# A change to a kernel

A Trainium2 kernel in raw Bass. Each change is traced through the code before it is run; then its result is given, and at the end why.

## The inputs

From the reference program:

~~~python
D_MODEL = 1024
BATCH = 1
SEQ = 512
DEPTH = 2
RMS_EPS = 1e-6
L2_EPS = 1e-6
CHUNK = 64
CONV_K = 4
GDN_HEADS = 4
GDN_DK = 128
GDN_DV = 128
HGRN_HEADS = 4
HGRN_DK = 128
HGRN_DV = 128
RET_HEADS = 4
RET_DK = D_MODEL // RET_HEADS
RET_DV = 2 * RET_DK
ROPE_BASE = 10000.0
N_GROUPS = 4
EXPERTS_PER_GROUP = 4
N_EXPERTS = N_GROUPS * EXPERTS_PER_GROUP
D_EXPERT = 256
TOP_K_INNER = 2
N_EVEN = (DEPTH + 1) // 2
N_ODD = DEPTH // 2
GDN_QK_W = GDN_HEADS * GDN_DK
GDN_V_W = GDN_HEADS * GDN_DV
GDN_CONV_W = 2 * GDN_QK_W + GDN_V_W
HGRN_K_W = HGRN_HEADS * HGRN_DK
HGRN_V_W = HGRN_HEADS * HGRN_DV
EVEN_SPLITS = (GDN_CONV_W, GDN_V_W, GDN_HEADS, GDN_HEADS, HGRN_K_W, HGRN_K_W, HGRN_V_W, HGRN_V_W)
EVEN_IN = sum(EVEN_SPLITS)
EVEN_MIX_W = GDN_V_W + HGRN_V_W
RET_QK_W = RET_HEADS * RET_DK
RET_V_W = RET_HEADS * RET_DV
ODD_SPLITS = (RET_QK_W, RET_QK_W, RET_V_W, RET_V_W)
ODD_IN = sum(ODD_SPLITS)
ODD_MIX_W = RET_V_W
kernel_name = 'hybrid_gdn_hgrn2_retnet_hmoe'
def setup_inputs(seed: int = 0) -> dict:
    key = jax.random.key(seed)
    ks = jax.random.split(key, 24)
    f32 = jnp.float32
    def normal(k, shape, scale):
        return scale * jax.random.normal(k, shape, f32)
    def gain(k, shape):
        return 1.0 + 0.02 * jax.random.normal(k, shape, f32)
    dt = jnp.exp(jax.random.uniform(ks[6], (N_EVEN, GDN_HEADS), f32, math.log(1e-3), math.log(1e-1)))
    return {
        'x': normal(ks[0], (BATCH, SEQ, D_MODEL), 1.0),
        'norm_mix_w': gain(ks[1], (DEPTH, D_MODEL)),
        'norm_ffn_w': gain(ks[2], (DEPTH, D_MODEL)),
        'even_w_in': normal(ks[3], (N_EVEN, D_MODEL, EVEN_IN), D_MODEL ** -0.5),
        'gdn_conv_w': normal(ks[4], (N_EVEN, CONV_K, GDN_CONV_W), CONV_K ** -0.5),
        'gdn_a_log': jnp.log(jax.random.uniform(ks[5], (N_EVEN, GDN_HEADS), f32, 1.0, 16.0)),
        'gdn_dt_bias': dt + jnp.log(-jnp.expm1(-dt)),
        'gdn_norm_w': gain(ks[7], (N_EVEN, GDN_DV)),
        'hgrn_lb_logits': normal(ks[8], (DEPTH + 1, HGRN_K_W), 0.1),
        'hgrn_norm_w': gain(ks[9], (N_EVEN, HGRN_DV)),
        'even_w_out': normal(ks[10], (N_EVEN, EVEN_MIX_W, D_MODEL), EVEN_MIX_W ** -0.5),
        'odd_w_in': normal(ks[11], (N_ODD, D_MODEL, ODD_IN), D_MODEL ** -0.5),
        'ret_norm_w': gain(ks[12], (N_ODD, RET_DV)),
        'odd_w_out': normal(ks[13], (N_ODD, ODD_MIX_W, D_MODEL), ODD_MIX_W ** -0.5),
        'router_c_w': normal(ks[14], (DEPTH, D_MODEL, N_GROUPS), D_MODEL ** -0.5),
        'router_c_b': normal(ks[15], (DEPTH, N_GROUPS), 0.01),
        'router_f_w': normal(ks[16], (DEPTH, D_MODEL, N_EXPERTS), D_MODEL ** -0.5),
        'router_f_b': normal(ks[17], (DEPTH, N_EXPERTS), 0.01),
        'moe_w_gate_up': normal(ks[18], (DEPTH, N_EXPERTS, D_MODEL, 2 * D_EXPERT), D_MODEL ** -0.5),
        'moe_w_down': normal(ks[19], (DEPTH, N_EXPERTS, D_EXPERT, D_MODEL), D_EXPERT ** -0.5),
        'final_norm_w': gain(ks[20], (D_MODEL,)),
    }
def setup_inputs(seed=0):
    import zlib
    import numpy as np
    out = dict(_drawn_inputs(seed))
    spreads = {}
    factors = {'hgrn_lb_logits': 8.0,
     'ret_norm_w': 4.38,
     'router_c_b': 4.778,
     'router_f_b': 4.415,
     'final_norm_w': 2.957}
    for name, (base, spread) in spreads.items():
        noise = np.random.default_rng([zlib.crc32(name.encode()), seed]).standard_normal(out[name].shape)
        drawn = base * np.exp(spread * noise) if base else spread * noise
        out[name] = jnp.asarray(drawn.astype(out[name].dtype))
    for name, factor in factors.items():
        out[name] = (out[name] * factor).astype(out[name].dtype)
    return out
~~~

## The kernel

This version passes the check below. Parts that the changes do not touch are left out, as marked.

~~~python
from contextlib import ExitStack
import concourse.bass as bass
from concourse import mybir
import numpy as np
F32 = mybir.dt.float32
F32R = mybir.dt.float32r
I32 = mybir.dt.int32
I8 = mybir.dt.int8
BF16 = mybir.dt.bfloat16
U32 = mybir.dt.uint32
ALU = mybir.AluOpType
ACT = mybir.ActivationFunctionType
AX = mybir.AxisListType
P = 128
SEQ = 512
DM = 1024
NT = SEQ // P
KD = DM // P
NH = 4
# ... lines 20 to 24 left out
NE = 16
NG = 4
EPG = 4
# ... lines 28 to 33 left out
SLOT_TILES = NE + 7
EMPTY = 4096.0
LEVELS = (1, 2, 4, 8, 16, 32)
DVE_LO = range(26, 36)
# ... lines 38 to 47 left out
MOE_PIECE = (4 * 10, 4 * 26 + 6 * NE)
# ... lines 49 to 65 left out
def dve_splits_at(step):
    k = step[0]
    if k == "part" and step[1] == 7:
        at = splits_at(step) if step[3][0] > 0 else {0: [first_piece(7) + 2], 1: [first_piece(7) + 3]}.get(step[2], [])
    elif k == "piece" or k == "part" and step[3][0] == 0:
        at = [first_piece(step[1]) + step[2] + 2]
    else:
        at = []
    return [i for i in at if i in DVE_LO]
def raw_slot(i):
    for m in MOE_PIECE:
# ... lines 77 to 88 left out
def rot_index(db):
    return [b for b, (_, w, _) in enumerate(BLOCKS) if isinstance(w, tuple) and w[0] in ("rq", "rk")].index(db)
def rotary(i):
    if any(m <= i < m + 6 * NE for m in MOE_PIECE):
        return False
    which = BLOCKS[i // 4 if i < MOE_PIECE[0] else (i - 6 * NE) // 4][1]
    return isinstance(which, tuple) and which[0] in ("rq", "rk")
def evac_engine(db):
    kind, which, _ = BLOCKS[db]
    return "dve" if kind.endswith("out") or isinstance(which, tuple) and which[0] != "rg" else "act"
def evac_count(db, t):
    return 4 * sum(evac_engine(b) == evac_engine(db) for b in range(db)) + t + 1
# ... lines 101 to 107 stand in the diff
    return {0: (0,), 1: (1, 2), 3: (3, 4), 5: (5, 6)}.get(c, ())
def schedule():
    s = [("norm", 0)]
# ... lines 111 to 115 left out
    def part(db, kp, *ts):
        return ("part", db, kp, ts)
# ... lines 118 to 129 left out
    s += [part(4, 0, 2, 3), ("X", 0), ("X", 1), part(4, 1, 0, 1), ("M", 0), ("M", 1)]
# ... lines 131 to 236 left out
def build(nc, a, out):
    ctx = ExitStack()
    with ctx:
# ... lines 240 to 248 left out
        X = sb("x", [P, NT, DM])
        HTH = sb("hT_hi", [P, KD, SEQ], F32R)
        HTL = sb("hT_lo", [P, KD, SEQ], F32R)
# ... lines 252 to 256 left out
        small = sb("small", [P, 420])
# ... lines 258 to 266 left out
        idx = sb("slot_rows", [P, 2, SLOT_TILES], I32)
        cur = sb("cur_rows", [P, 4], U32)
        eid = sb("overflow_expert", [1, 8], I32)
        ps = ctx.enter_context(nc.psum_tensor("ps", [P, 8, 512], F32))
        def reg(off, n):
            return ar[:, off:off + n]
        def rounded(off, n):
            return ar_r[:, off:off + n]
        def v3(ap, k):
            return ap.rearrange("p (k n) -> p k n", k=k)
        ss = small[:, 0:4]
        ms = small[:, 4:8]
        rs = small[:, 8:12]
        mhalf, phalf = small[:, 12:28], small[:, 28:44]
        onec = small[:, 412:413]
# ... lines 282 to 318 left out
        def by_group(n):
# ... lines 320 to 359 left out
        def hrow(T):
            return reg(4096 + 1024 * T if T < 2 else 9216 + 1024 * (T - 2), 1024)
        def wb(n):
            return ps[:, 0:2, :].rearrange("p b n -> p (b n)") if n == 0 else reg(6144, 1024)
# ... lines 364 to 376 left out
        def s_(name):
            if name not in SEM:
                SEM[name] = sem(name)
            return SEM[name]
# ... lines 381 to 460 left out
        class Line:
# ... lines 462 to 471 left out
            def read(self, ins, name):
                assert SIDE[SIDE_AT[name]][1] == self.who, name
                assert SIDE_READ[name] == self.reads + 1, (name, SIDE_READ[name], self.reads)
                self.reads += 1
                self(ins, tile_read[self.who])
        def bc_h(ap, n=P):
            return ap.unsqueeze(2).broadcast_to([ap.shape[0], 4, n])
        def bc_m(ap, n=4):
            return ap.unsqueeze(1).broadcast_to([ap.shape[0], n, ap.shape[1]])
        def halves(ap, s):
            pair = ap.rearrange("p x (b u) -> p x b u", u=2 * s)
            return pair[:, :, :, 0:s], pair[:, :, :, s:2 * s]
        def level_made(n, pr):
            return 2 * n + pr + 1
        def cols(T, w=P):
            return slice(T * w, T * w + w)
        def mm3(dst, lh, ll, rh, rl, first, last):
            nc.tensor.matmul(dst, lh, rh, start=first, stop=False)
# ... lines 490 to 499 left out
        RO = 12288
        def bf(off, n):
            return reg(off, n // 2).bitcast(BF16)
        Lst = reg(RO, 128)
        Lst_b, ones_b = bf(RO + 128, 128), bf(RO + 192, 128)
        lg = v3(reg(RO + 256, 80), 4)
# ... lines 506 to 516 stand in the diff
        above = v3(reg(RO + 1064, 48), NE)
        ovc, ovx, onesrow = (reg(RO + 1112 + 18 * n, NE + 1) for n in range(3))
        ovt = reg(RO + 1166, NE)
        slotf = reg(RO + 1182, 8)
        slots_u, slotA, slotB = (reg(RO + n, 8).bitcast(U32) for n in (1190, 1198, 2554))
        rw = v3(reg(RO + 1206, 160), 8)
        iotas = reg(RO + 1366, 43 + SLOT_TILES + P)
# ... lines 524 to 530 stand in the diff
        hotB = v3(bf(RO + 1868, 8 * P), 8)
# ... lines 532 to 537 stand in the diff
        nw = reg(RO + 2554 + 8, KD)
        w12 = small[:, 404:412]
        def overflow_flag(eng, l):
# ... lines 541 to 558 left out
        def _(sp):
            def load_x(T):
                sp.dma_start(X[:, T, :], a["x"][0].rearrange("(T p) d -> T p d", p=P)[T]).then_inc(s_(f"x_loaded{T}"), 16)
# ... lines 562 to 604 left out
            after = MOE_PIECE[0] + 6 * NE
# ... lines 606 to 621 left out
        def _(pool):
            L = Line(pool, "pool")
            def lo(i):
                if i >= NPIECE or lo_by_dve(i):
                    return
                pool.wait_ge(hi_done, i + 1)
                wait_spl_free(pool, i)
                pool.tensor_tensor(columns_of(i, wl[:, i % NSPL, :, :]), raw_columns(i), columns_of(i, wh[:, i % NSPL, :, :]).bitcast(F32),
                                   ALU.subtract).then_inc(lo_pool, 1)
            def first_lo(n):
                if n == 0:
                    for i in range(3):
                        lo(i)
            def rsqrt(dst, src, n, ready, count, on):
                pool.wait_ge(ready, count)
                pool.tensor_tensor(dst, src, mhalf[:, 0:n], ALU.pow).then_inc(on, 1)
            def norm_scale(n, T):
                pool.wait_ge(s_("norm_ss"), 4 * n + T + 1)
                L(pool.tensor_scalar(ms[:, T:T + 1], ss[:, T:T + 1], EPS, None, ALU.add))
                pool.tensor_tensor(rs[:, T:T + 1], ms[:, T:T + 1], mhalf[:, 0:1], ALU.pow).then_inc(s_("norm_r"), 1)
            def carry():
                pool.tensor_tensor(gate_cell[:, :], mhalf[:, 0:1], mhalf[:, 0:1], ALU.add)
            def moe(l):
                m = MOE_PIECE[l]
                last_row = pool.to_reg(SEQ - 1)
                last_pair_row = pool.to_reg(2 * SEQ - 1)
                pool.wait_ge(s_("rows_known"), l + 1)
# ... lines 649 to 651 left out
                def gather(par):
                    pool.indirect_dma_start(out=xg[:, par, :], out_offset=None, in_=hs_dram[l],
                                            in_offset=bass.IndirectOffsetOnAxis(ap=idx[:, 0, par:par + 1].bitcast(U32), axis=0),
# ... lines 655 to 660 stand in the diff
                    col = it * 2 + (2 + par)
                    col = slice(col, col + 1) if isinstance(col, int) else bass.ds(col, 1)
                    pool.tensor_copy(cur[:, par:par + 1], idx[:, 0, col].bitcast(U32)).then_inc(G, 1)
# ... lines 664 to 667 left out
                def scatter(it, par, g):
                    col = it * 2 + par
                    col = slice(col, col + 1) if isinstance(col, int) else bass.ds(col, 1)
                    pool.tensor_copy(cur[:, 2 + par:3 + par], idx[:, 1, col].bitcast(U32)).then_inc(G, 1)
                    pool.wait_ge(G, g)
# ... lines 673 to 680 left out
                for par in range(2):
                    gather_ahead(0, par)
                    pool.wait_ge(G, 32 * l + par + 1)
                    gather_now(0, par)
                def two_experts(it):
                    for par in range(2):
                        gather_ahead(it + 1, par)
                        pool.wait_ge(G, it * 4 + (32 * l + 2 * par + 3))
# ... lines 689 to 731 left out
            for step in SCHEDULE:
                if step[0] in ("piece", "part", "rows"):
                    for i in splits_at(step):
                        lo(i)
# ... lines 736 to 739 left out
                elif step[0] == "outnorm":
                    lo(first_piece(step[2]) + 5)
# ... lines 742 to 749 left out
                elif step[0] == "onorm":
                    w, Ts = step[1:]
                    n = len(Ts)
                    rsqrt(ors[:, 4 * Ts[0]:4 * Ts[0] + 4 * n], oss[:, 4 * Ts[0]:4 * Ts[0] + 4 * n], 4 * n, s_("o_ms"),
                          onorm_count(w, Ts), s_("o_r"))
                elif step[0] == "evac" and BLOCKS[step[1]][1] and isinstance(BLOCKS[step[1]][1], tuple) and BLOCKS[step[1]][1][0] == "rg":
# ... lines 756 to 762 stand in the diff
            A = Line(act, "act")
            dense_reads = [0]
            def hi(i):
# ... lines 766 to 773 left out
            def consts():
                act.wait_ge(s_("consts_loaded"), 16 * 10)
                A(act.activation(wba_h[:, :, :], wba_raw, ACT.Copy), s_("consts_split"))
                act.wait_ge(s_("lb_args"), 1)
                A(act.activation(lbt[:, 0:12], lbt[:, 0:12], ACT.Exp), s_("consts_split"))
            def square(n, T):
                act.wait_ge(*x_ready(n, T))
                A(act.activation(squares(n), X[:, T, :], ACT.Square, scale=DM ** -0.5, accum_out=ss[:, T:T + 1]), s_("norm_ss"))
            def transposed(n, T):
                for g in range(2):
                    name = ("hT", n, T, g)
                    tile_is_ready(act, name)
                    A(act.activation(HTH[:, 4 * g:4 * g + 4, cols(T)], v3(tile(name), 4), ACT.Copy), s_("hT_hi_made"))
# ... lines 787 to 806 left out
            def outnorm(l, db):
                n = 2 * l + 1
                def store(T):
                    if T < NT - 1:
                        act.wait_ge(s_("h_ready"), h_count(n, T))
                    act.dma_start(hs_dram[l].rearrange("(T p) d -> T p d", p=P)[T], hrow(T)).then_inc(s_(f"h_stored{T // 2}"), 16)
# ... lines 813 to 823 left out
                act.wait_ge(s_("norm_w_applied"), 2 * l + 2)
                act.wait_ge(s_("norm_r"), 4 * n + NT)
# ... lines 826 to 828 left out
            def load_wb(n):
                act.dma_start(wb(n), NORM_W[n].rearrange("(a n) -> a n", a=1).broadcast_to([P, DM])).then_inc(s_("wb_loaded"), 16)
# ... lines 831 to 898 left out
            def evac(db, ts_=tuple(range(4))):
# ... lines 900 to 944 left out
                elif kind == "odd_in":
                    nm, h = which
                    if nm in ("rq", "rk"):
                        half_of = rq_half if nm == "rq" else rk_half
                        for hh in range(2):
                            for c in range(2):
                                act.wait_ge(s_("rot_full"), 4 * rot_index(db) + 2 * hh + c + 1)
                                A(act.activation(half_of(hh, c, 0), rot_temp(hh, c), ACT.Copy), s_("rot_hi"))
                    elif nm == "rv":
                        if h > 0:
                            tile_is_ready(act, ("ro", h - 1, NT - 1))
                        for t in range(4):
                            src = dense_tile(db, t)
                            A(act.activation(rv_half(t, 0), src, ACT.Copy), s_("rv_hi"))
                    else:
                        act.wait_ge(s_("rot_ready"), 4 * (h // 2) + 4)
                        for t in range(4):
# ... lines 962 to 965 left out
                            A(act.activation(gt[:, t % 2, :], src, ACT.Silu), rd)
            def ro(h):
                for T in range(NT):
                    name = ("ro", h, T)
                    tile_is_ready(act, name)
                    A(act.activation(Y1[:, T, h * RDV:(h + 1) * RDV], tile(name), ACT.Copy))
                    if T == 0 and h > 0:
                        act.wait_ge(s_("ro_r"), h)
                    A.read(act.activation(tile(name), tile(name), ACT.Square, accum_out=oss[:, T:T + 1]), name)
            def moe(l):
                m = MOE_PIECE[l]
                act.wait_ge(s_("r_cexp"), l + 1)
# ... lines 978 to 983 stand in the diff
                    act.activation(sg[:, par, :], ps[:, par, 0:FE], ACT.Silu).then_inc(s_("silu_done"), 1)
                xT_hi(l, 0, 0)
                hi(m + 4)
# ... lines 987 to 1027 left out
                with act.If(n > 0):
                    with act.Fori(0, 7) as j:
# ... lines 1030 to 1033 left out
                        act.activation(sg[:, 0, :], ps[:, 0, 0:FE], ACT.Silu).then_inc(s_(f"ov_silu{l}"), 1)
# ... lines 1035 to 1049 left out
            for step in SCHEDULE:
# ... lines 1051 to 1081 left out
                elif k == "X":
# ... lines 1083 to 1099 left out
                elif k == "evac":
                    if step[1] in (8, 24):
# ... lines 1102 to 1104 left out
                        for dst, src in ((Lst, a["c_Lst"]), (iotas, a["c_iota"]),
                                         (bias[:, 0:4], a["router_c_b"][l].rearrange("(a n) -> a n", a=1).broadcast_to([P, 4])),
                                         (bias[:, 4:20], a["router_f_b"][l].rearrange("(a n) -> a n", a=1).broadcast_to([P, NE])),
# ... lines 1108 to 1114 stand in the diff
                        evac(step[1])
                elif k == "yT":
                    yT(*step[1:])
# ... lines 1118 to 1124 left out
                elif k == "moe":
                    hi(MOE_PIECE[step[1]] + 3)
                    moe(step[1])
        @block.vector
        def _(dve):
            D = Line(dve, "dve")
            tt, ts, stt = dve.tensor_tensor, dve.tensor_scalar, dve.scalar_tensor_tensor
# ... lines 1132 to 1153 left out
            def norm(n):
# ... lines 1155 to 1162 left out
                for T in range(NT):
# ... lines 1164 to 1168 left out
                    dve.wait_ge(s_("norm_r"), 4 * n + T + 1)
# ... lines 1170 to 1176 left out
            def scaled(l, T):
                n = 2 * l + 1
                dve.wait_ge(s_("norm_r"), 4 * n + T + 1)
                D(stt(hrow(T), X[:, T, :], rs[:, T:T + 1], wb(n), ALU.mult, ALU.mult), s_("h_ready"))
            def outnorm(l, db):
                c0 = BLOCKS[db][2]
                def add(T):
                    dve.wait_ge(dense_ready, 4 * db + T + 1)
                    x = X[:, T, c0:c0 + 512]
# ... lines 1186 to 1188 left out
                D(tt(rw, rw, nw.unsqueeze(2).broadcast_to([P, KD, 20]), ALU.mult), s_("norm_w_applied"))
                D(dve.tensor_copy(Lst_b, Lst))
                D(dve.memset(ones_b, 1.0))
                D(dve.memset(onesrow, 1.0))
                D(dve.memset(ovc[:, 0:1], 0.0))
                D(dve.memset(any80[:, 64:80], 0.0))
# ... lines 1195 to 1197 left out
                add(1)
                dve.wait_ge(s_("wb_loaded"), 16 * (2 * l + 1))
                scaled(l, 0)
# ... lines 1201 to 1211 stand in the diff
                    dve.wait_ge(s_("hT_hi_made"), hT_hi_count(nm))
                    hi, lo = (x[:, 4 * g:4 * g + 4, cols(T)] for x in ((HTH2, HTL2) if name[0:3] == ("yT", 1, 0) else (HTH, HTL)))
                    if name[0:2] == ("yT", 0):
                        D.read(stt(lo, v3(tile(nm), 4), head_w[:, g:g + 1], hi.bitcast(F32), ALU.mult, ALU.subtract), nm)
                    else:
                        D.read(tt(lo, v3(tile(nm), 4), hi.bitcast(F32), ALU.subtract), nm)
            def gate_inputs():
                tile_is_ready(dve, "ba_tok")
                t = v3(tile("ba_tok")[:, 0:64], 8)
                for n in range(2):
                    D(tt(v3(zsp, 8)[half(n), :, :], t[half(n), :, 4 + 2 * n:6 + 2 * n], bc_m(dtb[half(n), 2 * n:2 * n + 2], 8), ALU.add))
                D(dve.tensor_copy(v3(beta, 8)[half(0), :, :], t[half(0), :, 0:2]))
                D.read(dve.tensor_copy(v3(beta, 8)[half(1), :, :], t[half(1), :, 2:4]), "ba_tok")
                D(ts(spt, zsp, -1.0, None, ALU.mult))
                D(tt(esp, zsp, spt, ALU.max), s_("z_ready"))
            def bc_b(ap, n=CH):
                return ap.unsqueeze(2).broadcast_to([P, ap.shape[1], n])
            def of(g, n=8):
                return slice(n * g, n * g + n)
            def q_sums():
                tile_is_ready(dve, "nq")
                D.read(ts(qss, tile("nq")[:, 0:16], EPS, None, ALU.add), "nq")
# ... lines 1234 to 1300 left out
                    tile_is_ready(dve, ("so", c))
# ... lines 1302 to 1317 left out
            def oscale(w, Ts):
                dve.wait_ge(s_("o_r"), onorm_count(w, Ts))
# ... lines 1320 to 1328 left out
            def of_pair(ap, pr):
# ... lines 1330 to 1365 left out
            def lo(i):
                dve.wait_ge(hi_done, i + 1)
                wait_spl_free(dve, i)
                tt(wl[:, i % NSPL, :, :], raw_at(i), wh[:, i % NSPL, :, :].bitcast(F32), ALU.subtract).then_inc(lo_dve, 1)
            def dense_read_by_act(db, t):
                dve.wait_ge(dense_read["act"], evac_count(db, t))
            def evac(db, ts_=tuple(range(4))):
# ... lines 1373 to 1418 left out
                elif kind == "odd_in" and which[0] == "rv":
                    for t in range(4):
                        dve.wait_ge(s_("rv_hi"), 4 * which[1] + t + 1)
                        D(tt(rv_half(t, 1), ps[:, t, :], rv_half(t, 0).bitcast(F32), ALU.subtract), dense_read["dve"])
                elif kind == "odd_in" and which[0] == "rg":
                    h = which[1]
                    dve.wait_ge(s_("ro_r"), h + 1)
                    for t in range(4):
                        dense_read_by_act(db, t)
                        y = Y1[:, t, h * RDV:(h + 1) * RDV]
                        D(stt(y, y, ors[:, t:t + 1], gt[:, t % 2, :], ALU.mult, ALU.mult))
                        D(tt(y, y, rnw, ALU.mult), s_("g_used"))
                elif kind.endswith("out"):
                    for t in range(4):
                        dve.wait_ge(dense_ready, 4 * db + t + 1)
                        x = X[:, t, c0:c0 + 512]
                        D(tt(x, x, ps[:, t, :], ALU.add), dense_read["dve"])
            def score(h):
# ... lines 1437 to 1439 left out
                for J in range(NT):
# ... lines 1441 to 1443 left out
                    D(tt(hi, sc, DH[:, 0:n], ALU.mult))
                    D(tt(t, sc, DH[:, 0:n], ALU.mult))
                    D.read(tt(rat_half(J, 1), t, hi.bitcast(F32), ALU.subtract), ("sc", h, J))
# ... lines 1447 to 1497 stand in the diff
                D(tt(slotv, slotv, over, ALU.add))
                D(tt(sl8, oh, slotv.unsqueeze(2).broadcast_to([P, 4, 2, NE]), ALU.mult))
                D(dve.tensor_reduce(slotf, sl8.rearrange("p T j e -> p (T j) e"), AX.X, ALU.add))
                D(dve.tensor_copy(slots_u, slotf))
            def overflow_hot():
                n7 = SLOT_TILES - NE
# ... lines 1504 to 1511 stand in the diff
            def overflow_rows(l):
                dve.wait_ge(s_("r_rows"), 2 * l + 2)
                slot_rows(over_at, slice(NE, SLOT_TILES), None)
                D(tt(v3(cmp7, 7), bc_m(ovx[:, 1:NE + 1], 7), iota8[:, 0:7].unsqueeze(2).broadcast_to([P, 7, 16]), ALU.is_le))
                D(dve.tensor_reduce(eidf[:, 0:7], v3(cmp7, 7), AX.X, ALU.add))
                D(ts(eidf[:, 0:7], eidf[:, 0:7], float(NE - 1), None, ALU.min))
                D(dve.tensor_copy(eidf[:, 7:8], ovx[:, NE:NE + 1]))
                D(dve.tensor_copy(eid[:, :], eidf[0:1, :]), s_("slots_known"))
            def pair_weights(l):
                dve.wait_ge(s_("r_exp"), 2 * l + 2)
                D(dve.tensor_reduce(gp, r_a, AX.X, ALU.add))
                D(ts(mx, ed, 1.0, None, ALU.add))
                D(tt(gp, gp, mx, ALU.mult))
                w = v3(w12, 4)
                D(dve.reciprocal(w[:, :, 0], gp))
                D(tt(w[:, :, 1], w[:, :, 0], ed, ALU.mult))
            def xT_lo(l, e, par):
                for g in range(2):
                    dve.wait_ge(s_("xT_hi"), e * 2 + (32 * l + g + 1))
                    tt(HTL[:, 2 * par + g, :], ps[:, 4 + g, :], HTH[:, 2 * par + g, :].bitcast(F32), ALU.subtract).then_inc(s_("xT_lo"), 1)
            def moe(l):
                m = MOE_PIECE[l]
                route(l)
                def lo_in(n, it=0):
                    dve.wait_ge(hi_done, it * 12 + (n + 1))
                    tt(wl[:, n % NSPL, :, :], raw_at(in_turn(n, it)), wh[:, n % NSPL, :, :].bitcast(F32),
                       ALU.subtract).then_inc(lo_dve, 1)
                def gated(E, par):
# ... lines 1540 to 1547 stand in the diff
                lo_in(m + 5)
                xT_lo(l, 1, 1)
                lo_in(m + 6)
# ... lines 1551 to 1553 left out
                def expert(it, par):
# ... lines 1555 to 1558 left out
                    tt(HTL[:, 4 + par, 0:256], ps[:, 6, 0:256], HTH[:, 4 + par, 0:256].bitcast(F32), ALU.subtract)\
                        .then_inc(s_("aT_lo"), 1)
                    if not last or par == 0:
                        for j in (3, 4, 5, 6):
                            lo_in(b + j, it)
# ... lines 1564 to 1566 left out
                        lo_in(b + 7, it)
                        if not last:
                            lo_in(b + 8, it)
# ... lines 1570 to 1582 left out
            dve.memset(onec, 1.0).then_inc(s_("one_row_set"), 1)
# ... lines 1584 to 1651 left out
        def _(pe):
            mm = nc.tensor.matmul
# ... lines 1654 to 1687 left out
            def rawT(l, half, T):
                pe.wait_ge(dense_read["dve"], evac_count((8, 24)[l] + half, T))
                t = open_tile(("xT", l, half, T))
                for j in range(4):
                    c = 512 * half + P * j
                    ins = tr(t[:, cols(j)], X[:, T, c:c + P], ident[:, :])
                done(ins)
            def outnorm(l, db):
# ... lines 1696 to 1709 left out
                def logits(T, halves_of_row=(0, 1)):
                    for hf in halves_of_row:
                        if hf == 1:
# ... lines 1713 to 1719 stand in the diff
                rawT(l, 1, 0)
                finish(2)
                tile_is_read(pe, ("xT", l, 0, NT - 1))
                pe.wait_ge(s_("norm_w_applied"), 2 * l + 1)
                logits(0)
                rawT(l, 1, 1)
                finish(3, (2,))
# ... lines 1727 to 1736 stand in the diff
                        pe.wait_ge(s_("z_used"), 4 + T + 1)
                    else:
                        pe.wait_ge(s_("g_used"), 4 * (2 * kh + 1) + T + 1)
# ... lines 1740 to 1752 left out
            def ba_by_token():
                tile_is_read(pe, "ba")
                t = open_tile("ba_tok")
                for c in range(NC):
                    for n in range(2):
                        ins = mm(t[half(n), 8 * c:8 * c + 8], baT[:, CH * c:CH * c + CH], ident[0:8, 0:8], start=True, stop=True)
# ... lines 1759 to 1779 left out
            def piece(db, kp, part=tuple(range(NT))):
# ... lines 1781 to 1788 left out
                for t in part:
# ... lines 1790 to 1792 left out
                    for k2 in range(2):
                        k = 2 * kp + k2
                        first, last = kp == 0 and k2 == 0, kp == 3 and k2 == 1
# ... lines 1796 to 1887 left out
                tile_is_read(pe, ("X", g))
# ... lines 1889 to 1931 left out
                t = open_tile(("so", c))
# ... lines 1933 to 2029 left out
            def warm(n):
                for _ in range(n):
                    mm(ps[:, 3, :], HTH[:, 7, 0:P], HTH[:, 6, :], start=True, stop=True)
            def slots_to_rows(dst, token, nobody, hot):
                mm(dst, ones_b, nobody, start=True, stop=False)
                for n in range(8):
                    if n % 4 == 0:
                        pe.wait_ge(s_("r_hot"), hot + n // 4 + 1)
                    ins = mm(dst, hotB[:, n, :], token[:, n, :], start=False, stop=n == 7)
                return ins
            def moe(l):
# ... lines 2041 to 2057 stand in the diff
                    return n % NSPL
                def gate_up(par, j, n, it=0):
                    sl = split_ready(n, it)
# ... lines 2061 to 2068 left out
                warm(4)
# ... lines 2070 to 2077 left out
                pe.wait_ge(s_("r_hot"), 4 * l + 4)
                slots_to_rows(over_at, hotO, empty[:, 2 * NE - SLOT_TILES:SLOT_TILES], 4 * l + 2).then_inc(s_("r_rows"), 1)
# ... lines 2080 to 2207 left out
def shape_constants():
    i = np.arange(P)
    same = i[:, None] // CH == i[None, :] // CH
    c = {"c_ident": np.eye(P), "c_U": same & (i[:, None] <= i[None, :])}
    row, col = i[:, None] % CH, np.arange(CH)[None, :]
    b16 = row // 16 == col // 16
    c["c_gm"] = np.stack([row <= col, b16 & (row < col), ~b16 & (row < col), row > col, row == col], 1)
    c["c_Lst"] = i[:, None] < i[None, :]
# ... lines 2216 to 2222 stand in the diff
    f = np.float32
    inv = f(1.0) / (f(10000.0) ** np.linspace(0.0, 1.0, RDK // 2, dtype=f))
    ang = (np.arange(SEQ, dtype=f)[None, :] * inv.astype(f)[:, None]).astype(f).astype(np.float64)
    c["c_cos"], c["c_sin"] = np.cos(ang), np.sin(ang)
    lg = np.log(1.0 - 2.0 ** (-5.0 - np.arange(NH)))
    rel = np.arange(SEQ)[None, :] - i[:, None]
    c["c_decay"] = np.where(rel >= 0, np.exp(np.maximum(rel, 0) * lg[:, None, None]), 0.0) * RDK ** -0.5
    c = {k: np.ascontiguousarray(v, dtype=np.float32) for k, v in c.items()}
    j, i = np.arange(CH // 2)[None, :], i[:, None] % CH
    lv = [(i // (2 * s) == j // s) & (i % (2 * s) < s) for s in LEVELS]
    c["c_lv"] = np.ascontiguousarray(np.stack(lv, 1), dtype=np.float32)
# ... lines 2234 to 2237 left out
def kernel(**inputs):
# ... lines 2239 to 2242 left out
    for name, v in [(n, inputs[n]) for n in _INS] + sorted(shape_constants().items()):
        v = np.ascontiguousarray(v)
# ... lines 2245 to 2250 left out
~~~

## The check

Each version is built for the chip and then run in the instruction-level simulator with its race detector on. The run must end, and the outputs must be finite and agree with the reference within bounds. A version can fail by a data race, a semaphore race, a deadlock, NaN or inf, wrong values, a read of memory that it has not written, or a refusal by the build. The simulator fills memory that was never written with NaN and refuses most reads of bytes that still belong to an earlier tile.

## Change 1, to the kernel above

~~~diff
--- before.py
+++ after.py
@@ -101,7 +101,7 @@
 def h_count(n, T):
     return sum(NT - (m in (1, 3)) for m in range(n)) + T + 1
 def lo_by_dve(i):
-    return i in DVE_LO or any(m + 2 <= i < m + 6 * NE for m in MOE_PIECE)
+    return i in DVE_LO or any(m + 4 <= i < m + 6 * NE for m in MOE_PIECE)
 def lo_count(i):
     return sum(lo_by_dve(j) == lo_by_dve(i) for j in range(i + 1)) + 4 * lo_by_dve(i)
 def states_of(c):
@@ -506,11 +506,10 @@
         bias = reg(RO + 336, 20)
         any80 = bf(RO + 356, 80)
         cd = v3(reg(RO + 400, 16), 4)
-        ckey = v3(reg(RO + 416, 16), 4)
-        other = v3(reg(RO + 432, 16), 4)
         r_a = v3(reg(RO + 448, 16), 4)
-        mx, kmax, gp, ed, m1, m2 = (reg(RO + 464 + 4 * n, 4) for n in range(6))
-        fm, fd, fkey = (v3(reg(RO + 488 + 64 * n, 64), 4) for n in range(3))
+        mx, gp, ed = (reg(RO + 464 + 4 * n, 4) for n in range(3))
+        top = v3(reg(RO + 476, 8), 4)
+        ahead, rank, ranked = reg(RO + 2576, 160), reg(RO + 2736, 80), reg(RO + 2816, 64)
         oh = reg(RO + 680, 128).rearrange("p (T j e) -> p T j e", T=4, j=2)
         sl8 = reg(RO + 808, 128).rearrange("p (T j e) -> p T j e", T=4, j=2)
         over, slotv = (v3(reg(RO + 936 + 64 * n, 64), 4) for n in range(2))
@@ -524,7 +523,7 @@
         iota8, offs16, limits, past16 = iotas[:, 0:8], iotas[:, 8:24], iotas[:, 24:27], iotas[:, 27:43]
         iotaA, iotaB = iotas[:, 43:43 + SLOT_TILES], iotas[:, 43 + SLOT_TILES:43 + SLOT_TILES + P]
         tokv = reg(RO + 1560, 16)
-        first = reg(RO + 1576, NE)
+        beaten_by = reg(RO + 1576, NE)
         hitA = v3(bf(RO + 1592, 8 * (SLOT_TILES - NE)), 8)
         hotA = v3(bf(RO + 1684, 16 * NE), 8)
         hotO = v3(bf(RO + 1812, 16 * (SLOT_TILES - NE)), 8)
@@ -532,6 +531,7 @@
         empty = bf(RO + 2500, 2 * NE)
         logits_at = ps[:, 0:2, 0:40].rearrange("p b (t c) -> p t b c", t=2)
         rows_at, over_at = ps[:, 2, 0:2 * NE], ps[:, 7, P:P + 2 * (SLOT_TILES - NE)]
+        place_at = ps[:, 2, 64:144]
         rowf = reg(RO + 2530, SLOT_TILES)
         eidf = reg(RO + 2380, 8)
         cmp7 = reg(RO + 2388, 112)
@@ -655,6 +655,8 @@
                                             bounds_check=last_row, oob_is_err=False).then_inc(s_(f"xg_loaded{par}"), 16)
                 gather(0)
                 gather(1)
+                lo(m + 2)
+                lo(m + 3)
                 G = s_("pool_moe")
                 def gather_ahead(it, par):
                     pool.wait_ge(s_("xT_ready"), it * 4 + (32 * l + 2 * par + 2))
@@ -756,7 +758,6 @@
                     h = BLOCKS[step[1]][1][1]
                     rsqrt(ors[:, 0:4], oss[:, 0:4], 4, s_("ro_ms"), h + 1, s_("ro_r"))
                 elif step[0] == "moe":
-                    lo(MOE_PIECE[step[1]] + 3)
                     moe(step[1])
         @block.scalar
         def _(act):
@@ -978,6 +979,7 @@
                 A(act.activation(r_a, cd, ACT.Exp), s_("r_exp"))
                 act.wait_ge(s_("r_eexp"), l + 1)
                 A(act.activation(ed, ed, ACT.Exp), s_("r_exp"))
+                A(act.activation(small[:, 414:415], onec, ACT.Silu))
                 used = s_("moe_used")
                 def silu(E, par, count):
                     act.wait_ge(used, count)
@@ -1108,7 +1110,7 @@
                                          (rw[:, :, 0:4], a["router_c_w"][l].rearrange("(k p) c -> p k c", p=P)),
                                          (rw[:, :, 4:20], a["router_f_w"][l].rearrange("(k p) c -> p k c", p=P)),
                                          (nw, a["norm_ffn_w"][l].rearrange("(k p) -> p k", p=P)),
-                                         (tokv, a["c_tok"]), (first, a["c_first"])):
+                                         (tokv, a["c_tok"]), (beaten_by, a["c_beat"])):
                             with nc.allow_non_contiguous_dma(reason="one value of a norm weight per partition and block"):
                                 act.dma_start(dst, src).then_inc(s_("router_loaded"), 16)
                     if not BLOCKS[step[1]][0].endswith("out"):
@@ -1201,11 +1203,13 @@
                 add(2)
                 scaled(l, 1)
                 scaled(l, 2)
+                ranks(l, 0)
                 add(3)
+                D(tt(hrow(NT - 1), X[:, NT - 1, :], wb(2 * l + 1), ALU.mult), s_("norm_w_applied"))
                 name = ("xT", l, 1, NT - 1)
                 tile_is_ready(dve, name)
                 D.read(dve.tensor_copy(hTf[:, 4:8, cols(NT - 1)], v3(tile(name), 4)), name)
-                D(tt(hrow(NT - 1), X[:, NT - 1, :], wb(2 * l + 1), ALU.mult), s_("norm_w_applied"))
+                slots(l, 0)
             def lo_tiles(name, T):
                 for g in range(2):
                     nm = name + (g,)
@@ -1447,51 +1451,55 @@
             def ro(h):
                 tile_is_read(dve, ("ro", h, NT - 1))
                 D(ts(oss[:, 0:4], oss[:, 0:4], 1.0 / RDV, EPS, ALU.mult, ALU.add), s_("ro_ms"))
+            def ranks(l, G):
+                Ts = slice(2 * G, 2 * G + 2)
+                dve.wait_ge(s_("norm_r"), 4 * (2 * l + 1) + 2 * G + 2)
+                dve.wait_ge(s_("r_logits"), 2 * l + G + 1)
+                D(tt(lg[:, Ts, :], logits_at[:, G, :, :], rs[:, Ts].unsqueeze(2).broadcast_to([P, 2, 20]), ALU.mult))
+                D(tt(lg[:, Ts, :], lg[:, Ts, :], bc_m(bias, 2), ALU.add))
+                of4 = reg(RO + 256, 80)[:, 40 * G:40 * G + 40].rearrange("p (g e) -> p g e", e=4)
+                D(tt(ahead.rearrange("p (g i j) -> p g i j", i=4, j=4), of4.unsqueeze(2).broadcast_to([P, 10, 4, 4]),
+                     of4.unsqueeze(3).broadcast_to([P, 10, 4, 4]), ALU.subtract))
+                D(tt(v3(ahead, 10), v3(ahead, 10), bc_m(beaten_by, 10), ALU.is_gt))
+                D(dve.tensor_reduce(rank[:, 40 * G:40 * G + 40], v3(ahead, 40), AX.X, ALU.add))
+                r = v3(rank, 4)[:, Ts, :]
+                by_group = r[:, :, 0:4].unsqueeze(3).broadcast_to([P, 2, 4, 4])
+                among = v3(ranked, 4)[:, Ts, :]
+                D(stt(among.rearrange("p T (g e) -> p T g e", g=4), by_group, 8.0, r[:, :, 4:20].rearrange("p T (g e) -> p T g e", g=4), ALU.mult, ALU.add))
+                D(ts(any80[:, 32 * G:32 * G + 32], ranked[:, 32 * G:32 * G + 32], 1.0, None, ALU.is_le), s_("r_any"))
+                D(tt(oh[:, Ts, :, :], among.unsqueeze(2).broadcast_to([P, 2, 2, NE]),
+                     iota8[:, 0:2].unsqueeze(1).unsqueeze(3).broadcast_to([P, 2, 2, NE]), ALU.is_equal))
+            def slots(l, G):
+                Ts, n = slice(2 * G, 2 * G + 2), slice(4 * G, 4 * G + 4)
+                dve.wait_ge(s_("r_pos"), 2 * l + G + 1)
+                at = v3(place_at[:, 0:64], 4)[:, Ts, :]
+                D(tt(sl8[:, Ts, :, :], oh[:, Ts, :, :], at.unsqueeze(2).broadcast_to([P, 2, 2, NE]), ALU.mult))
+                D(dve.tensor_reduce(slotf[:, n], sl8[:, Ts, :, :].rearrange("p T j e -> p (T j) e"), AX.X, ALU.add))
+                D(tt(hotA[:, n, :].rearrange("p n (j e) -> p n j e", j=2),
+                     oh[:, Ts, :, :].rearrange("p T j e -> p (T j) e").unsqueeze(2).broadcast_to([P, 4, 2, NE]),
+                     tokv.rearrange("p (j n) -> p n j", j=2)[:, n, :].unsqueeze(3).broadcast_to([P, 4, 2, NE]), ALU.mult))
+                D(tt(hotB[:, n, :], iotaB.unsqueeze(1).broadcast_to([P, 4, P]), slotf[:, n].unsqueeze(2).broadcast_to([P, 4, P]), ALU.is_equal),
+                  s_("r_hot"))
             def route(l):
-                dve.wait_ge(s_("norm_r"), 4 * (2 * l + 1) + NT)
-                dve.wait_ge(s_("r_logits"), l + 1)
-                by_bank = lg.rearrange("p (t b) c -> p t b c", b=2)
-                D(tt(by_bank, logits_at, rs.rearrange("p (t b) -> p t b", b=2).unsqueeze(3).broadcast_to([P, 2, 2, 20]), ALU.mult))
-                D(tt(lg, lg, bc_m(bias), ALU.add))
-                c, f = lg[:, :, 0:4], lg[:, :, 4:20]
-                D(dve.tensor_reduce(mx, c, AX.X, ALU.max))
-                D(tt(cd, c, bc_h(mx, 4), ALU.subtract), s_("r_cexp"))
-                D(stt(ckey, cd, 0.0, bc_m(first[:, NE - 4:NE]), ALU.is_equal, ALU.mult))
-                D(dve.tensor_reduce(kmax, ckey, AX.X, ALU.max))
-                D(tt(other, ckey, bc_h(kmax, 4), ALU.is_lt))
-                D(stt(fm.rearrange("p T (g e) -> p T g e", g=4), other.unsqueeze(3).broadcast_to([P, 4, 4, 4]), -1e30,
-                      f.rearrange("p T (g e) -> p T g e", g=4), ALU.mult, ALU.add))
-                for j, m in enumerate((m1, m2)):
-                    D(dve.tensor_reduce(m, fm, AX.X, ALU.max))
-                    D(tt(fd, fm, bc_h(m, NE), ALU.subtract))
-                    D(stt(fkey, fd, 0.0, bc_m(first), ALU.is_equal, ALU.mult))
-                    D(dve.tensor_reduce(kmax, fkey, AX.X, ALU.max))
-                    D(tt(oh[:, :, j, :], fkey, bc_h(kmax, NE), ALU.is_equal))
-                    if j == 0:
-                        D(stt(fm, oh[:, :, 0, :], -2e30, fm, ALU.mult, ALU.add))
-                D(tt(v3(any80[:, 0:64], 4), oh[:, :, 0, :], oh[:, :, 1, :], ALU.add), s_("r_any"))
-                D(tt(ed, m2, m1, ALU.subtract), s_("r_eexp"))
-                for j in range(2):
-                    c, of_pair = slice(NE * j, NE * (j + 1)), tokv[:, 8 * j:8 * j + 8]
-                    D(tt(hotA[:, :, c], oh.rearrange("p T j e -> p (T j) e"), of_pair.unsqueeze(2).broadcast_to([P, 8, NE]), ALU.mult))
-                dve.wait_ge(s_("r_pos"), l + 1)
-                at, count = v3(ps[:, 7, 0:64], 4), ps[:, 7, 64:80]
-                D(tt(sl8, oh, at.unsqueeze(2).broadcast_to([P, 4, 2, NE]), ALU.mult))
-                D(dve.tensor_reduce(slotf, sl8.rearrange("p T j e -> p (T j) e"), AX.X, ALU.add))
-                for n in (0, 4):
-                    D(tt(hotB[:, n:n + 4, :], iotaB.unsqueeze(1).broadcast_to([P, 4, P]),
-                         slotf[:, n:n + 4].unsqueeze(2).broadcast_to([P, 4, P]), ALU.is_equal), s_("r_hot"))
+                ranks(l, 1)
+                slots(l, 1)
+                dve.wait_ge(s_("r_rows"), 2 * l + 1)
+                slot_rows(rows_at, slice(0, NE), s_("rows_known"))
+                D(dve.tensor_reduce(mx, lg[:, :, 0:4], AX.X, ALU.max))
+                D(tt(cd, lg[:, :, 0:4], bc_h(mx, 4), ALU.subtract), s_("r_cexp"))
+                D(tt(sl8, oh, lg[:, :, 4:20].unsqueeze(2).broadcast_to([P, 4, 2, NE]), ALU.mult))
+                D(dve.tensor_reduce(top, sl8, AX.X, ALU.add))
+                D(tt(ed, top[:, :, 1], top[:, :, 0], ALU.subtract), s_("r_eexp"))
+                count = place_at[:, 64:80]
                 D(tt(above, count.unsqueeze(2).broadcast_to([P, NE, 3]), limits.unsqueeze(1).broadcast_to([P, NE, 3]), ALU.is_gt))
                 D(dve.tensor_reduce(ovc[:, 1:NE + 1], above, AX.X, ALU.add))
                 D(dve.tensor_tensor_scan(ovx, onesrow, ovc, 0.0, ALU.mult, ALU.add))
-                dve.wait_ge(s_("r_rows"), 2 * l + 1)
-                slot_rows(rows_at, slice(0, NE), s_("rows_known"))
             def slot_rows(found, c, on):
                 D(dve.tensor_reduce(rowf[:, c], v3(found, 2).rearrange("p j n -> p n j"), AX.X, ALU.add))
                 D(dve.tensor_copy(idx[:, 1, c], rowf[:, c]))
                 D(ts(idx[:, 0, c], idx[:, 1, c], 1, None, ALU.logical_shift_right), on)
             def overflow_slots(l):
-                at = v3(ps[:, 7, 0:64], 4)
+                at = v3(place_at[:, 0:64], 4)
                 D(stt(ovt, ovx[:, 0:NE], 128.0, past16, ALU.mult, ALU.add))
                 D(stt(over, at, 128.0, bc_m(ovt), ALU.is_ge, ALU.mult))
                 D(tt(slotv, at, bc_m(offs16), ALU.add))
@@ -1504,8 +1512,8 @@
                 D(ts(slotB, slots_u, P - 1, None, ALU.bitwise_and))
                 D(ts(slotA, slots_u, 7, None, ALU.logical_shift_right))
                 D(tt(hitA, iotaA[:, NE:SLOT_TILES].unsqueeze(1).broadcast_to([P, 8, n7]), slotA.unsqueeze(2).broadcast_to([P, 8, n7]), ALU.is_equal))
-                for j in range(2):
-                    D(tt(hotO[:, :, n7 * j:n7 * (j + 1)], hitA, tokv[:, 8 * j:8 * j + 8].unsqueeze(2).broadcast_to([P, 8, n7]), ALU.mult))
+                D(tt(hotO.rearrange("p n (j e) -> p n j e", j=2), hitA.unsqueeze(2).broadcast_to([P, 8, 2, n7]),
+                     tokv.rearrange("p (j n) -> p n j", j=2).unsqueeze(3).broadcast_to([P, 8, 2, n7]), ALU.mult))
                 for n in (0, 4):
                     D(tt(hotB[:, n:n + 4, :], iotaB.unsqueeze(1).broadcast_to([P, 4, P]),
                          slotB[:, n:n + 4].unsqueeze(2).broadcast_to([P, 4, P]), ALU.is_equal), s_("r_hot"))
@@ -1540,8 +1548,6 @@
                     dve.wait_ge(s_("silu_done"), E + 1)
                     tt(aact[:, par, :], sg[:, par, :], ps[:, par, FE:2 * FE], ALU.mult).then_inc(s_("act_done"), 1)
                 overflow_slots(l)
-                lo_in(m + 2)
-                lo_in(m + 3)
                 overflow_hot()
                 xT_lo(l, 0, 0)
                 lo_in(m + 4)
@@ -1713,7 +1719,7 @@
                             tile_is_read(pe, ("xT", l, 1, T))
                         for k in range(4 * hf, 4 * hf + 4):
                             ins = mm(logits_at[:, T // 2, T % 2, :], hTf[:, k, cols(T)], rw[:, k, :], start=k == 0, stop=k == KD - 1)
-                    if T == NT - 1 and halves_of_row[-1] == 1:
+                    if T in (1, NT - 1) and halves_of_row[-1] == 1:
                         ins.then_inc(s_("r_logits"), 1)
                 finish(0)
                 finish(1)
@@ -1727,10 +1733,22 @@
                 logits(1)
                 rawT(l, 1, 2)
                 finish(3, (3,))
+                places(l, 0)
                 logits(3, (0,))
+                rawT(l, 1, 3)
                 logits(2)
-                rawT(l, 1, 3)
                 logits(3, (1,))
+            def places(l, G):
+                c = slice(32 * G, 32 + 48 * G)
+                pe.wait_ge(s_("r_any"), 2 * l + G + 1)
+                mm(place_at[:, c], Lst_b, any80[:, c], start=True, stop=False)
+                for T in range(2 * G + 1 + G):
+                    first = max(2 * G, T + 1)
+                    after = slice(NE * first, c.stop)
+                    n = (c.stop - NE * first) // NE
+                    held = any80[:, NE * T:NE * T + NE].unsqueeze(1).broadcast_to([P, n, NE])
+                    ins = mm(v3(place_at[:, after], n), ones_b, held, start=False, stop=T == 2 * G + G)
+                ins.then_inc(s_("r_pos"), 1)
             def yT(l, kh, Ts):
                 for T in Ts:
                     if l == 0:
@@ -2041,17 +2059,12 @@
                 m = MOE_PIECE[l]
                 for t in range(4):
                     tile_is_read(pe, SIDE[SIDE_AT[("xT", l, 1, NT - 1)] - t][0])
-                pe.wait_ge(s_("r_any"), l + 1)
-                mm(ps[:, 7, 0:80], Lst_b, any80, start=True, stop=False)
-                for T in range(NT):
-                    held = any80[:, NE * T:NE * T + NE].unsqueeze(1).broadcast_to([P, NT - T, NE])
-                    ins = mm(v3(ps[:, 7, NE * (T + 1):80], NT - T), ones_b, held, start=False, stop=T == NT - 1)
-                ins.then_inc(s_("r_pos"), 1)
+                places(l, 1)
                 slots_to_rows(rows_at, hotA, empty, 4 * l).then_inc(s_("r_rows"), 1)
-                warm(14)
+                warm(10)
                 def split_ready(n, it):
                     pe.wait_ge(hi_done, it * 12 + (n + 1))
-                    if n < m + 2:
+                    if n < m + 4:
                         pe.wait_ge(lo_pool, lo_count(n))
                     else:
                         pe.wait_ge(lo_dve, it * 12 + lo_count(n))
@@ -2216,7 +2229,8 @@
     T, j = np.arange(NT), np.arange(2)
     pair_row, tile_row = 2 * i[:, None, None] + 0 * T[None, :, None] + j, 2 * P * T[None, :, None] - EMPTY + 0 * (i[:, None, None] + j)
     c["c_tok"] = np.concatenate([pair_row.reshape(P, 8), tile_row.reshape(P, 8)], 1)
-    c["c_first"] = np.broadcast_to(np.arange(NE, 0, -1), (P, NE))
+    j = np.arange(EPG)
+    c["c_beat"] = np.broadcast_to(np.where(j[None, :] < j[:, None], -np.finfo(np.float32).tiny, 0.0).reshape(-1), (P, NE))
     e = np.arange(NE)
     row = np.concatenate([np.arange(8), P * e, P * np.arange(1, 4), P * (NE - 1 - e), np.arange(SLOT_TILES), i])
     c["c_iota"] = np.broadcast_to(row, (P, row.size))
~~~

### Trace

1. Hunks in order.
- `lo_by_dve` threshold m+2 → m+4: pieces m+2, m+3 go to Pool (`lo_pool`).
- Scratch at RO: `ckey`, `other`, `kmax`, `m1`, `m2`, `fm`, `fd`, `fkey` go; `top`, `ahead`, `rank`, `ranked` come.
- `first` → `beaten_by`, loaded from `c_beat`.
- `place_at = ps[:, 2, 64:144]` replaces `ps[:, 7, 0:80]`.
- Pool: `lo(m + 2)`, `lo(m + 3)` after the gathers; `lo(MOE_PIECE+3)` removed.
- ACT: dummy Silu into `small[:, 414:415]`.
- DVE outnorm: `ranks(l, 0)`, `slots(l, 0)`; the last `hrow` product moves up.
- `route` splits into `ranks`/`slots` by G; `hotO` in one op; two `lo_in` removed.
- PE: `r_logits` twice per layer, `rawT(l, 1, 3)` earlier, `places(l, 0)` in outnorm, `places(l, 1)` in moe, `warm(10)`, `split_ready` at m+4.
- Constant `c_beat`.

2. Scratch. `mx` 464–468, `gp` 468–472, `ed` 472–476, `top` 476–484, all below `oh` at 680. `nw` ends at 2570; `ahead` 2576–2736, `rank` 2736–2816, `ranked` 2816–2880. They are disjoint from `slotB` (2554–2562) and `hotB` (1868–2380). The size of `ar` and other users of 14864–15168 are in lines left out.

3. Ranking values. `of4` is [P,10,4]; `ahead[g,i,j]` = l_j − l_i; `c_beat` flattens [i,j], with −tiny for j<i, so an equal earlier entry counts as ahead. `rank` is 0..3 in each group. `8*rank_group + rank_expert` is 0 or 1 only for the best two experts of the best group, so `is_le 1.0` and the equality with `iota8[:, 0:2]` give the mask and both one-hots. Every operand has at most three free dimensions. `top` is [P,4,2] and `ed` is second minus first, as before. The values agree.

4. Do the logits of a half share a bank with a writer? `logits_at` is rearranged to `p t b c`, so index T//2 is the column block and T%2 the bank: tiles 0, 1 are banks 0, 1 at columns 0:20, tiles 2, 3 the same banks at 20:40. `logits(3,(0,))` then opens bank 1, `logits(2)` bank 0, so neither `start=True` breaks the other group. `ranks(l,0)` reads both banks; the next PE write there is `logits(3, (0,))`, after `places(l, 0)` has waited for `r_any`, which comes after that read in DVE order. No collision there.

5. `places`. G=0: columns 0:32 with start, then T=0 adds to 16:32, n=1, stop. G=1: columns 32:80 with start, then T=0 and 1 add to 32:80 (n=3), T=2 to 48:80 (n=2), T=3 to 64:80 (n=1, stop). The second start clears bank 2's bits, but data in 0:32 stays and nothing accumulates there again. Prefixes and counts are right.

6. Is bank 2 free for `places(l, 0)`? Dense tile 2 lies there and `add(2)` reads it; `rawT(l, 1, 2)` waits for `dense_read["dve"]` at that tile, and `r_any` comes after `add(2)`. For `places(l, 1)`, the wait `r_any` 2l+2 follows `slots(l, 0)` in DVE order, so that earlier read of bank 2 is over.

7. What does PE write to bank 2 after `places(l, 1)`? `slots_to_rows(rows_at, hotA, empty, 4 * l)`, with `rows_at = ps[:, 2, 0:2 * NE]`, the same bank. Its first `mm(dst, ones_b, nobody, start=True, stop=False)` has no wait. At n=0 it waits for `r_hot` ≥ 4l+1. For l=0 that is 1, already given by `slots(l, 0)`. So the first matmul and n=0..3 run straight behind `places(l, 1)`; only n=4 waits for 4l+2.

8. What does DVE do then? In `slots(l, 1)`, `dve.wait_ge(s_("r_pos"), 2 * l + G + 1)` is met by the last placing matmul, and `tt(sl8..., at...)` reads `ps[:, 2, 96:128]`. The second `r_hot`, which follows that read, is not awaited by PE until n=4. Thus one bank, all four quadrants, has a PE write and a DVE read that nothing orders. The Trainium skill's PSUM page says the hardware does not arbitrate such a pair, even at disjoint columns, and raises `PSUM_COLLISION`; its rule is to guard by bank × quadrant.

9. Does any other line order them? In the old code placing was in bank 7 and rows in bank 2, so PE could begin rows during the DVE read. The other call, into `over_at` in bank 7, has `pe.wait_ge(s_("r_hot"), 4 * l + 4)` in front of it; the rows call has none. `places(l, 1)` waits only before its own writes. The bytes (0:32 against 96:128) are disjoint, so a detector by address alone would not see the pair; the bank rule does.

10. Is there a wait cycle in outnorm? `ranks(l,0)` needs `logits(1)`; PE reaches `places(l, 0)` only after `finish(3, (3,))`, so `add(3)` has its tile; DVE's `slots(l,0)` needs `r_pos` 2l+1, given by that `places`. `rawT(l, 1, 3)` waits for `add(3)`, which stands before DVE's wait for its tile. Everything drains.

11. Pool splits. `lo(m+2)`, `lo(m+3)` wait for `hi_done` m+3, m+4; ACT runs `hi(m+3)` before its `moe`. `lo_count` follows `lo_by_dve`, and `split_ready` switches at the same m+4. Whether the loop's n starts at m+4 is in lines left out. DVE's first `lo_in` is now m+4, which matches.

12. Silu reads `onec` after `r_cexp`, later in DVE order than its memset. `hrow(3)` and `norm_w_applied` keep their counts: the first 2l+1 is still the `rw` product. `hotO`'s single op yields the same [n, j, e] layout.

13. Ranking: the arithmetic and waits hold elsewhere; the one fault found is the move of `place_at` into the bank of `rows_at`, where the opening row matmuls and the read in `slots(l, 1)` are unordered in each layer. The forecast is a data race as a PSUM bank conflict, with remaining doubt over whether the detector goes by bank.

Verdict before the run: it fails with a data race (chance of passing: 27 in 100).

### Result

The version was refused by the build.

~~~text
AssertionError: scalar_tensor_tensor: in0 lowers to [[22528, 128], [20, 2], [1, 4], [0, 4]], which has 3 free dimensions of more than one element; the compiler back end takes at most two besides the partition dimension (contiguous dimensions merge: slice or rearrange the operand so that they do, or issue one scalar_tensor_tensor per outer index) (the compiler back end: "ScalarTensorTensor instruction requires 2D or 3D inputs")
  line 1130, in build: @block.vector
  line 1600, in _: outnorm(*step[1:])
  line 1206, in outnorm: ranks(l, 0)
  line 1468, in ranks: D(stt(among.rearrange("p T (g e) -> p T g e", g=4), by_group, 8.0, r[:, :, 4:20].rearrange("p T (g e) -> p T g e", g=4), ALU.mult, ALU.add))
~~~

## Trying a fix

The build refuses `scalar_tensor_tensor` in `ranks(l, 0)`. Its `in0` is `by_group`, whose free pairs are [20, 2] for the tiles, [1, 4] for the groups and [0, 4] for the repeat over experts. Two tiles of four groups step by 20, not by 4, so nothing merges and three dimensions remain where two are allowed. The replaced line read `other`, where tile and group merged. The slip is new with `by_group`; `tensor_tensor` takes three, and no other printed `stt` of the change has it. The repair issues one `stt` per tile, which keeps the layout of `rank`. Step 8 names a second fault that this refusal hid: row matmuls enter bank 2 while `slots(l, 1)` reads it. A wait for `r_hot` at 4l+2 puts them after that read.

~~~diff
--- before.py
+++ after.py
@@ -1464,7 +1464,8 @@
                 D(dve.tensor_reduce(rank[:, 40 * G:40 * G + 40], v3(ahead, 40), AX.X, ALU.add))
                 r = v3(rank, 4)[:, Ts, :]
-                by_group = r[:, :, 0:4].unsqueeze(3).broadcast_to([P, 2, 4, 4])
                 among = v3(ranked, 4)[:, Ts, :]
-                D(stt(among.rearrange("p T (g e) -> p T g e", g=4), by_group, 8.0, r[:, :, 4:20].rearrange("p T (g e) -> p T g e", g=4), ALU.mult, ALU.add))
+                for t in range(2):
+                    D(stt(among[:, t, :].rearrange("p (g e) -> p g e", g=4), r[:, t, 0:4].unsqueeze(2).broadcast_to([P, 4, 4]), 8.0,
+                          r[:, t, 4:20].rearrange("p (g e) -> p g e", g=4), ALU.mult, ALU.add))
                 D(ts(any80[:, 32 * G:32 * G + 32], ranked[:, 32 * G:32 * G + 32], 1.0, None, ALU.is_le), s_("r_any"))
                 D(tt(oh[:, Ts, :, :], among.unsqueeze(2).broadcast_to([P, 2, 2, NE]),
@@ -2061,4 +2062,5 @@
                     tile_is_read(pe, SIDE[SIDE_AT[("xT", l, 1, NT - 1)] - t][0])
                 places(l, 1)
+                pe.wait_ge(s_("r_hot"), 4 * l + 2)
                 slots_to_rows(rows_at, hotA, empty, 4 * l).then_inc(s_("r_rows"), 1)
                 warm(10)
~~~

Each `stt` now has at most two free dimensions, and both go through `D` without a named semaphore, so no printed count moves. The new wait makes no cycle: `slots(l, 1)` needs only `r_pos`, which `places(l, 1)` gives first. The remaining doubt lies in left-out lines: other users of the scratch near RO + 2576, later writers of bank 2 beside the overflow reads, and the Pool splits. A pass is more likely than not. Chance of passing: 70 in 100.

The patched version passed the check.

The run confirms that the build takes one `stt` per tile; the patched version was not run on a chip. The patch cures the refusal and keeps the whole change. The wait on `r_hot` was never tested alone, so the bank fault stays unproven by any run. It gives up overlap of the first row matmuls with `slots(l, 1)`. Moving `rows_at` to bank 7, which placing left, might be another mend, but whether bank 7 is free then rests on lines left out.

## Why change 1 failed

The rule that decides the case comes from the build's message: a `scalar_tensor_tensor` operand may keep two free dimensions, counted after merging, and a broadcast's zero step does not merge with a unit step. Before the change, packing protected these lines: `ckey` and `other` held four tiles of four groups with nothing between them, while `rank` puts 16 expert ranks between one tile's group ranks and the next's.

On a chip. The build refuses this version, so no program exists and nothing reaches a chip.

The trace in hindsight. Step 3 went wrong: "Every operand has at most three free dimensions." The count was right, but three was assumed to be legal for every Vector instruction. The two-input `tt` does take three here: `of4.unsqueeze(2).broadcast_to([P, 10, 4, 4])` stays in the patched version. The `stt` on `by_group` was never lowered to steps and counts; doing so, beside the removed `stt` on `other`, would have shown an operand beyond any printed precedent. Step 13 therefore forecast a data race for a version that the build refuses before any race could be seen.

Steps 7 and 8 named a second fault, which the build never reached, so no run shows whether the check would report it. Their counts hold: `r_hot` at 4l+1 is given by `slots(l, 0)`, so the first row matmuls could write bank 2 during the read in `slots(l, 1)`. The Trainium skill's PSUM page forbids this per bank and quadrant. In the patched version the wait for `r_hot` at 4l+2 stands in front of them.

To carry over. When a rewrite gives `scalar_tensor_tensor` a new sliced, broadcast or rearranged operand, lower each operand to step and count, merge contiguous dimensions, and require at most two free ones of more than one element. A shape that `tensor_tensor` accepts is no evidence for it.
